# A change to a kernel

A Trainium2 kernel in raw Bass. Each change is traced through the code before it is run; then its result is given, and at the end why.

## The inputs

From the reference program:

~~~python
D_MODEL = 1024
BATCH = 1
SEQ = 256
DEPTH = 1
N_MEM = 256
HEAD_DIM = 64
FOX_HEADS = D_MODEL // HEAD_DIM
FOX_W = FOX_HEADS * HEAD_DIM
SB_HEADS = D_MODEL // HEAD_DIM
SB_W = SB_HEADS * HEAD_DIM
LRU_W = D_MODEL
LRU_BLOCKS = D_MODEL // HEAD_DIM
LRU_BW = LRU_W // LRU_BLOCKS
LRU_CONV = 4
LRU_C = 8.0
MEM_HEADS = 4
MEM_HD = D_MODEL // MEM_HEADS
MEM_W = MEM_HEADS * MEM_HD
N_BRANCH = 4
BRANCH_W = D_MODEL
D_FF = ((8 * D_MODEL // 3 + 255) // 256) * 256
FFN_CONV = 3
Q_BLOCK = 128
EPS = 1e-6
N_IN = 3 * FOX_W + FOX_HEADS + 2 * LRU_W + 3 * SB_W + MEM_W + N_BRANCH * D_MODEL
DEPTH_2 = 2
GRID_W = 64
CTX_LEN = 256
BRANCH_W_2 = 512
NA_HEADS = 8
NA_DH = BRANCH_W_2 // NA_HEADS
NA_WIN_R = 8
NA_WIN_C = 16
DA_HEADS = 4
DA_DH = 64
DA_VD = 2 * DA_DH
DA_QK = DA_HEADS * 2 * DA_DH
GM_GROUPS = 4
GM_CHUNK = 128
GM_GW = BRANCH_W_2 // GM_GROUPS
N_BRANCH_2 = 3
N_EXPERTS = 16
EC_CAPACITY = 2
EXPERT_FF = 1024
ROPE_THETA = 10000.0
ROPE_AXIS = DA_DH // 2
N_MOD = 6
def setup_inputs(seed=0):
    out = dict(first_inputs(seed))
    for name, value in second_inputs(seed + 1).items():
        if name != "x":
            out[name + "_2"] = value
    return out
def setup_inputs(seed=0):
    import zlib
    import numpy as np
    out = dict(_drawn_inputs(seed))
    spreads = {}
    factors = {'attn_norm_g': 5.416,
     'mem_norm_g': 8.0,
     'fox_q_norm_g': 8.0,
     'fox_k_norm_g': 8.0,
     'lru_conv_b': 4.619,
     'lru_b_a': 21.411,
     'lru_b_x': 8.0,
     'mem_q_norm_g': 8.0,
     'mem_k_norm_g': 8.0,
     'b_gate': 8.0,
     'ffn_norm_g': 4.198,
     'ffn_conv_b': 8.0,
     'g_norm1_2': 3.32,
     'g_norm2_2': 4.277,
     'na_rpb_2': 25.742,
     'da_lam_q1_2': 7.172,
     'da_lam_k1_2': 8.0,
     'da_lam_q2_2': 5.335,
     'da_lam_k2_2': 43.196,
     'da_subln_g_2': 25.078,
     'gm_ln_g_2': 5.86,
     'gm_ln_b_2': 8.0,
     'gm_b_s_2': 3.535}
    for name, (base, spread) in spreads.items():
        noise = np.random.default_rng([zlib.crc32(name.encode()), seed]).standard_normal(out[name].shape)
        drawn = base * np.exp(spread * noise) if base else spread * noise
        out[name] = jnp.asarray(drawn.astype(out[name].dtype))
    for name, factor in factors.items():
        out[name] = (out[name] * factor).astype(out[name].dtype)
    return out
~~~

## The kernel

This version passes the check below. Parts that the changes do not touch are left out, as marked.

~~~python
import math
from contextlib import ExitStack
import numpy as np
import concourse.bass as bass
from concourse import mybir
F32 = mybir.dt.float32
F32R = mybir.dt.float32r
ACT = mybir.ActivationFunctionType
ALU = mybir.AluOpType
AX = mybir.AxisListType
P = 128
D = 1024
DC = D // P
T = 256
TT = T // P
HD = 64
HEADS = D // HD
FF = 2816
FC = FF // P
LAYERS = 2
BW = 512
BC = BW // P
NA_HEADS = BW // HD
EXPERTS = 16
CAP = 2 * T // EXPERTS
# ... lines 26 to 30 left out
R = 6
LOAD_TURN = R * 2 // math.gcd(R, 2)
PIECE = 1024
WORDS = 2 * PIECE
AHEAD = 3
NB = 8
CREDIT = 4
WK_WORDS = 20736
TRI = 3 * P
# ... lines 40 to 48 stand in the diff
PAR1 = {}
_at = 0
for _name, _n in (("attn_g", DC), ("mem_g", DC), ("ffn_g", DC), ("fox_q_g", 1), ("fox_k_g", 1),
                  ("mem_q_g", 2), ("mem_k_g", 2), ("conv_w", 4 * DC), ("conv_b", DC), ("b_a", DC),
                  ("b_x", DC), ("lam", DC), ("b_gate", 4 * DC), ("ffn_w", 3 * FC), ("ffn_b", FC),
                  ("b_forget", 1), ("w_forget", DC * 16)):
    PAR1[_name] = (_at, _at + _n)
    _at += _n
# ... lines 57 to 59 left out
for _name, _n in (("g1", DC), ("g2", DC), ("subln", 1), ("b_s", 4), ("lam_q", 2),
                  ("lam_k", 2), ("w_router", DC * 32), ("g_final", DC)):
    PAR2[_name] = (_at, _at + _n)
    _at += _n
N_PAR2 = _at
N_PAR = max(N_PAR1, N_PAR2)
TILE = DC * 512
STREAM_WORDS = (6 + 4 + 6 + 6 + 16 + 2 + FC // 2) * TILE + FC * D \
    + LAYERS * ((12 + 8) * TILE + 3 * 2 * (TILE + BC * 512) + 2 * TILE)
# ... lines 69 to 72 left out
BLOCK = 4 * PIECE
EXPERT_BLOCKS = EXPERT_PIECES // 4
BLOCKS = EXPERTS * EXPERT_BLOCKS
EXPERTS_AT = []
# ... lines 77 to 82 left out
RAW = np.zeros(PIECES + 64, int)
# ... lines 84 to 87 left out
def _mark():
    at = 22 * 4
    def steps(part, slots, split):
        nonlocal at
        for slot in slots:
# ... lines 93 to 100 left out
    for layer in range(LAYERS):
# ... lines 102 to 107 left out
        EXPERTS_AT.append(at)
    assert at == PIECES
_mark()
def _block_places(layer):
# ... lines 112 to 123 stand in the diff
    name = BLOCK_AT[layer][b]
    return sum((l, i) < (layer, b) and BLOCK_AT[l][i] == name for l in range(layer + 1) for i in range(BLOCKS))
def halved_ahead_of(layer, b):
    return sum((l, i) < (layer, b) and halved(l, i) for l in range(layer + 1) for i in range(BLOCKS))
def held_by(layer, b):
    return max((i for i in range(b) if BLOCK_AT[layer][i] == BLOCK_AT[layer][b]), default=None)
SPLIT_AT = [p for p in range(PIECES) if RAW[p] == SPLIT]
SPLIT_NO = np.concatenate([[0], np.cumsum(RAW == SPLIT)])
GPS_LOW = np.zeros(PIECES + 64, bool)
def _mark_low():
# ... lines 134 to 136 left out
    for lo, hi in ((24, 40), (88, 152), *((block + l * layer + 12, block + l * layer + 32) for l in range(LAYERS)),
                   (block + 32, block + 35)):
        GPS_LOW[split[lo:hi]] = True
_mark_low()
class Cursor:
    def __init__(self, who):
# ... lines 143 to 148 left out
        self.turn = 0
# ... lines 150 to 165 left out
    def place(self, g):
        while len(self.places) <= g:
            b = self.ring[self.turn % len(self.ring)]
            self.places.append((b, self.uses[b]))
            self.uses[b] += 1
            self.turn += 1
        return self.places[g]
    def set_ring(self, banks):
# ... lines 174 to 176 left out
        self.ring, self.turn = list(banks), 0
    def next_bank(self):
        if self.g < len(self.places):
            return self.places[self.g]
        b = self.ring[self.turn % len(self.ring)]
# ... lines 182 to 194 left out
def span(i, n):
    return slice(i * n, i * n + n) if isinstance(i, int) else bass.ds(i * n, n)
def build(nc, a, out):
    ctx = ExitStack()
# ... lines 199 to 204 stand in the diff
            hi_place = place.enter_context(nc.sbuf_tensor("hi_place", [P, 2, WORDS], F32))
            A_place = place.enter_context(nc.sbuf_tensor("A_place", [P, 2, DC, 2 * T], F32))
            const = place.enter_context(nc.sbuf_tensor("const", [P, N_CONST], F32))
        ring_lo = ctx.enter_context(nc.sbuf_tensor("ring_lo", [P, R, WORDS], F32R))
        WKR = ctx.enter_context(nc.sbuf_tensor("WKR", [P, WK_WORDS], F32R))
        piece_hi = ctx.enter_context(nc.sbuf_tensor("piece_hi", [P, 4, PIECE], F32R))
        A = ctx.enter_context(nc.sbuf_tensor("A", [P, 2, DC, 2 * T], F32R))
        const_r = ctx.enter_context(nc.sbuf_tensor("const_r", [P, N_CONST], F32R))
        AH, AL = A[:, 0], A[:, 1]
        XT = sb("XT", [P, DC, 2 * T])
        par = sb("par", [P, N_PAR])
        MOD = sb("MOD", [P, LAYERS * MODC, 2])
        ada_par = sb("ada_par", [P, LAYERS * MODC + 2 * DC])
        CS = sb("CS", [P, DC, 32])
        gmod = sb("gmod", [P, DC, 2])
        small = sb("small", [P, 64])
        nvar = sb("nvar", [P, 4])
        idle = sb("idle", [P, 2])
        hvar = sb("hvar", [P, 4, 16])
        ps = ctx.enter_context(nc.psum_tensor("ps", [P, 8, 512], F32))
        def cst(name):
            lo, hi = CONSTS[name]
            return const[:, lo:hi]
        def p1(name, c=0, n=1):
            lo = PAR1[name][0] + c
            return par[:, lo:lo + n]
        def p2(name, c=0, n=1):
            lo = PAR2[name][0] + c
            return par[:, lo:lo + n]
        ident = cst("ident")
        ones = cst("ones")
        sb_eye = const_r[:, CONSTS["causal"][0]:CONSTS["causal"][0] + P]
        sb_mask = const_r[:, CONSTS["sb_mask"][0]:CONSTS["sb_mask"][1]]
        ROWS = const[:, CONSTS["causal"][0]:CONSTS["causal"][0] + 512]
# ... lines 239 to 248 left out
        landed = [sem(f"landed{s}") for s in range(R)]
# ... lines 250 to 254 left out
        block_landed = {name: sem(f"block_landed_{name}") for name in BLOCK_NAMES}
        second_half_landed = sem("second_half_landed")
        block_used = sem("block_used")
        stage_done = sem("stage_done")
        loads = sem("loads")
# ... lines 260 to 365 left out
        def split_hi(act, cur):
            no, slot, at = int(SPLIT_NO[cur.s]), cur.s // 2 % R, cur.s % 2 * PIECE
            act.wait_ge(landed[slot], cur.piece_use(cur.s, 1, 16, 2 * R))
# ... lines 369 to 374 left out
        def split_lo(eng, cur):
            no, slot, at = int(SPLIT_NO[cur.s]), cur.s // 2 % R, cur.s % 2 * PIECE
            eng.wait_ge(hi_done[no % 4], cur.split_use(cur.s, 1))
            to, of, hi = ring_lo[:, slot, at:at + PIECE], ring[:, slot, at:at + PIECE], f32(piece_hi[:, no % 4, :])
            if cur.who == "dve":
                nc.vector.tensor_tensor(to, of, hi, ALU.subtract).then_inc(lo_done[no % 4], 1)
            else:
                nc.gpsimd.tensor_tensor(to, of, hi, ALU.subtract).then_inc(lo_done[no % 4], 1)
# ... lines 383 to 389 left out
        def split_ahead(eng, cur):
            while True:
                while RAW[cur.s] and cur.s < PIECES:
                    cur.s += 1
                if cur.s >= [*EXPERTS_AT, PIECES][cur.base("moe") // EXPERTS] or SPLIT_NO[cur.s] >= SPLIT_NO[cur.p] + AHEAD or cur.s > cur.p + 2 * R - 2:
# ... lines 395 to 404 left out
        def next_piece(eng, cur, n=1):
# ... lines 406 to 413 left out
        def raw_piece(pe, cur):
            slot, at = cur.p // 2 % R, cur.p % 2 * PIECE
            assert RAW[cur.p]
            pe.wait_ge(landed[slot], 16 * (cur.p // (2 * R) + 1))
# ... lines 418 to 423 stand in the diff
                return A_place[:, 1].rearrange("p k t -> p (k t)")
            if name in ("near", "far"):
                return wk({"near": 8192, "far": 12288}[name], BLOCK)
            slot = 2 * int(name[4])
            return ring[:, slot:slot + 2, :].rearrange("p a w -> p (a w)")
        spare_const = const[:, CONSTS["swap"][0]:CONSTS["swap"][0] + WORDS]
        spare_context = XT[:, :, T:2 * T]
        def block_half(pe, layer, b, q, n):
            name = BLOCK_AT[layer][b]
# ... lines 433 to 436 left out
            if name == "spare" and q < 2:
                at = 2 * (2 * q + n)
                return spare_context[:, at:at + 2, :]
            place = spare_const if name == "spare" else block_place(name)
            at = (q - 2 if name == "spare" else q) * PIECE + n * 512
# ... lines 442 to 444 left out
        def piece_of(pe, cur):
            assert RAW[cur.p] == SPLIT
            j, slot, at = int(SPLIT_NO[cur.p]) % 4, cur.p // 2 % R, cur.p % 2 * PIECE
            pe.wait_ge(lo_done[j], cur.split_use(cur.p, 1))
            cur.p += 1
            return piece_hi[:, j, :], ring_lo[:, slot, at:at + PIECE]
        def three(out_, l, r, first, last):
            nc.tensor.matmul(out_, l[0], r[0], start=first, stop=False)
            nc.tensor.matmul(out_, l[0], r[1], start=False, stop=False)
# ... lines 454 to 460 stand in the diff
                pe.wait_ge(bank_free[b], used)
            idle_products(pe, n, ps[:, b, 0:2 * P])
        def bank_parts(pe, cur, parts, turn=False):
            b = cur.bank()
            if cur.taken_before():
                pe.wait_ge(bank_free[b], cur.bank_use())
            for rows, at, n, pairs in parts:
                for k, (l, r) in enumerate(pairs):
                    if turn:
                        last = nc.tensor.transpose(ps[0:rows, b, at:at + n], l, r)
                    else:
                        last = nc.tensor.matmul(ps[0:rows, b, at:at + n], l, r,
                                                start=(k == 0), stop=(k == len(pairs) - 1))
            last.then_inc(bank_full[b], 1)
            cur.g += 1
        def read_bank(eng, cur, mine, op, piece=False):
# ... lines 477 to 485 left out
        def skip_fm(eng, cur, banks, kc=DC):
            for j in range(banks):
                read_bank(eng, cur, False, None, piece=(kc == DC or j % 2 == 1))
        def fm_banks(pe, cur, moving, n, banks, kc=DC, ready=None):
            for c in range(banks):
# ... lines 491 to 493 left out
                for k in range(kc):
                    block = c * kc + k
                    if block % 8 == 0:
                        hi, lo = piece_of(pe, cur)
# ... lines 498 to 500 left out
                    last = three(ps[:, b, 0:n], (hi[:, at], lo[:, at]), moving(k), k == 0, k == kc - 1)
# ... lines 502 to 507 left out
        def tm_piece(pe, cur, t0, tt, j):
            banks = [cur.bank(cur.g + m) for m in range(tt)]
            hi, lo = piece_of(pe, cur)
# ... lines 511 to 527 left out
        def copies(eng, who, cur, dst, banks, n, scale=1.0, func=None, tm=False, first=0, passed=0):
            if tm:
                next_piece(eng, cur, 3 - passed)
            for j in range(first, first + banks):
                def op(bank, j=j):
                    to, src = dst(j), bank[:, 0:n]
                    if len(to.shape) == 3:
                        src = src.rearrange("p (a t) -> p a t", a=to.shape[1])
# ... lines 536 to 540 left out
        def split_x_act(act, cur, groups):
            for src_, hi in groups:
                nc.scalar.activation(hi, src_, ACT.Copy).then_inc(x_hi, 1)
            cur.add("x", len(groups))
        def split_x_dve(dve, cur, groups):
            for n, (src_, hi, lo) in enumerate(groups):
                dve.wait_ge(x_hi, cur.base("x") + n + 1)
                nc.vector.tensor_tensor(lo, src_, f32(hi), ALU.subtract).then_inc(x_lo, 1)
# ... lines 549 to 576 left out
        def att_pe(pe, cur, at, also=lambda slot: None, idle_n=(0, 0)):
# ... lines 578 to 581 left out
            def scores(r):
# ... lines 583 to 587 left out
                for qt in range(2):
                    for a in range(2):
                        pairs = at["qk"](r, a, qt)
# ... lines 591 to 594 left out
            def turn(r, j):
# ... lines 596 to 646 left out
        def att_act(act, cur, steps, at, also=lambda slot: None):
# ... lines 648 to 651 left out
            def exps(r):
# ... lines 653 to 656 left out
                for a in range(2):
                    for qt in range(2):
                        src = t[:, a, qt, :] if at["bias"] else scores_of(r, nk)[:, a, qt, :]
# ... lines 660 to 663 left out
            def copy(r, j):
                act.wait_ge(att_turned, CREDIT + cbase + r * len(chunks) + j + 1)
                act.wait_ge(att_y, CREDIT + base + r)
                if nk > T:
                    dst, src = pt_all[:, chunks[j][0], :, :], ps[:, 4:6, :]
                    dst = dst.rearrange("p (b k) q -> p b (k q)", b=2)
                elif len(chunks[j]) == 2:
                    dst, src = pt_all[:, 0:2, 0:2, :].rearrange("p a k q -> p a (k q)"), ps[:, 4:6, :]
                else:
                    dst, src = pt_all[:, 0, 0:2, :].rearrange("p k q -> p (k q)"), ps[:, 4, :]
                nc.scalar.activation(dst, src, ACT.Copy).then_inc(att_copied, 1)
            def save(r):
                act.wait_ge(att_y, CREDIT + base + r + 1)
                dst, src = at["save"](r)
                nc.scalar.activation(dst, src, ACT.Copy).then_inc(att_saved, 1)
# ... lines 679 to 698 left out
        def att_dve(dve, cur, steps, at, also=lambda slot: None):
# ... lines 700 to 702 left out
            def maxima(r):
# ... lines 704 to 708 left out
                src = scores_of(r, nk)
                if at["bias"]:
                    dve.wait_ge(att_turned, CREDIT + cbase + (r + 1 - t_places(nk)) * nch)
                    at["bias"](r, src, steps, t_of(r, nk), read)
                    src = t_of(r, nk)
                nc.vector.tensor_reduce(nmax[r % 2], src, AX.X, ALU.max, negate=True).then_inc(att_nmax, 1)
# ... lines 715 to 765 left out
        CUM = wk(6400 + 6144 + 2048, 16, TRI)
# ... lines 767 to 778 left out
        def turn_in_read(eng, who, cur, tiles, col0, behind=None):
# ... lines 780 to 846 left out
        def main_norm_act(act, cur, steps, n, shift=None, split=True, streams=None):
# ... lines 848 to 863 left out
        def norm_low_dve(dve, cur, c, st, shift):
            tok = slice(st * T, (st + 1) * T)
            dve.wait_ge(x_hi, cur.base("x") + 1)
            if shift:
                nc.vector.scalar_tensor_tensor(AL[:, c, tok], HF[:, c, tok], shift(c, st), f32(AH[:, c, tok]),
                                               ALU.add, ALU.subtract).then_inc(x_lo, 1)
            else:
                nc.vector.tensor_tensor(AL[:, c, tok], HF[:, c, tok], f32(AH[:, c, tok]), ALU.subtract).then_inc(x_lo, 1)
            cur.add("x", 1)
        def main_norm_dve(dve, cur, steps, n, gain, shift=None, split=True, streams=None, between=lambda: None):
# ... lines 874 to 905 left out
        def norm_ready(pe, cur, n, streams=None):
# ... lines 907 to 911 left out
        def first_banks(pe, cur, moving, n, ready):
# ... lines 913 to 918 left out
            for k in range(DC):
                ready(k)
                at = slice(k * P, (k + 1) * P)
                for g, (hi, lo) in zip(gs, pieces):
                    last = three(ps[:, cur.bank(g), 0:n], (hi[:, at], lo[:, at]), moving(k), k == 0, k == DC - 1)
# ... lines 924 to 927 left out
        def head_norm(parts, chunks, width):
            at, placed = 0, []
            for j, (x, n, gain, post) in enumerate(parts):
                placed.append((x[:, :, 0:n], wk(2048 * j, chunks, n), slice(at, at + n // P), gain, post))
                at += n // P
# ... lines 933 to 939 stand in the diff
        def late_banks(cur, g, late):
            end = cur.g
            cur.g = g
            late()
            assert cur.g == g + TT
            return end
        def head_norm_pe(pe, cur, h, pieces=0, piece=lambda j: None, between=lambda: None, late=None):
# ... lines 947 to 965 left out
            for c in range(h["chunks"]):
# ... lines 967 to 970 left out
                else:
                    rows = lambda m: hvar[:, m, c * P // h["width"] * 2:c * P // h["width"] * 2 + 1].to_broadcast([P, P])
                bank_parts(pe, cur, [(P, m * P, P, [(rows(m), ident)]) for m in range(h["tiles"])], turn=True)
            cur.add("sq", len(h["parts"]))
            cur.add("r", 1)
        def head_norm_act(act, cur, steps, h, after_squares=lambda: None, ahead=lambda: None, between=lambda: None, late=None):
# ... lines 977 to 989 left out
        def qk_written(eng, cur, behind=0):
            for g in (cur.g - behind - 2, cur.g - behind - 1):
                eng.wait_ge(bank_free[cur.bank(g)], cur.bank_use(1, g))
        def head_norm_dve(dve, cur, steps, h, ahead=lambda: None, between=lambda: None, late=None):
# ... lines 994 to 1003 left out
            if h["width"] < P:
                steps(nc.vector.reciprocal(r, r))
                out = HEADS_OUT.rearrange("p m (e d) -> p (m e) d", e=HEADS)
                nc.vector.tensor_copy(out, hvar.rearrange("p m e -> p (m e)").unsqueeze(2).to_broadcast([P, 4 * HEADS, HD])).then_inc(norm_r, 1)
# ... lines 1008 to 1022 left out
        fox_norm = head_norm([(QT, T, lambda c: p1("fox_q_g"), HD ** -0.5), (KT, T, lambda c: p1("fox_k_g"), 1.0)],
                             DC, HD)
# ... lines 1025 to 1033 left out
        def v_pe(pe, cur, kv=0):
# ... lines 1035 to 1047 left out
        def v_read(eng, who, cur, h, passed=0):
            copies(eng, who, cur, lambda j: VT[:, j, h * 512:(h + 1) * 512], TT, 512, tm=True, passed=passed)
        def forget_pe(pe, cur):
            wf = p1("w_forget", 0, DC * 16).rearrange("p (k h) -> p k h", k=DC)
            bank_parts(pe, cur, [(16, 0, T, [(wf[:, k, :], HF[:, k, 0:T]) for k in range(DC)])])
# ... lines 1053 to 1063 left out
        def gates_dve(dve, steps):
            dve.wait_ge(fox_e, 1)
            steps(nc.vector.scalar_tensor_tensor(FG[0:16, 2, :], FG[0:16, 0, :], 0.0, FG[0:16, 1, :],
                                                 ALU.min, ALU.subtract))
            nc.vector.tensor_tensor_scan(FG[0:16, 0, :], FG[0:16, 3, :], FG[0:16, 2, :], 0.0, ALU.mult, ALU.add)\
                .then_inc(fox_cum, 1)
        def forget_pool(pool, cur):
            pool.wait_ge(fox_cum, 1)
# ... lines 1072 to 1084 stand in the diff
            return ps[:, 2 * (r % 2):2 * (r % 2) + 2, 0:TRI]
        fox_pt = wk(ATT_PT, 2, 512)[:, :, 0:TRI]
        later, earlier = slice(0, T), slice(T, TRI)
        def fox_pe(pe, cur, also):
# ... lines 1089 to 1097 left out
            def turn(r):
# ... lines 1099 to 1102 left out
                for a in range(2):
                    for at, block in ((0, 2), (1, 0), (2, 1)):
                        last = nc.tensor.transpose(ps[:, 4 + a, at * P:(at + 1) * P], t[:, a, block * P:(block + 1) * P], ident)
                last.then_inc(att_turned, 1)
            def product(r):
                pe.wait_ge(att_copied, CREDIT + r + 1)
                for k, rows, cols in ((0, slice(0, T), slice(0, T)), (1, slice(P, T), slice(T, TRI))):
# ... lines 1110 to 1117 left out
            for r in range(HEADS // 2):
                turn(r)
                also(2 * r + 1)
                product(r)
                if r + 1 < HEADS // 2:
                    also(2 * r + 2)
                if r + 2 < HEADS // 2:
                    scores(r + 2)
            fox_counts(cur)
        def fox_counts(cur):
            for kind in ("att", "att_c", "att_b"):
                cur.add(kind, HEADS // 2)
        def fox_act(act, cur, also):
# ... lines 1131 to 1140 left out
            for r in range(HEADS // 2):
                act.wait_ge(att_turned, CREDIT + r + 1)
                act.wait_ge(att_y, CREDIT + r)
                nc.scalar.activation(fox_pt, ps[:, 4:6, 0:TRI], ACT.Copy).then_inc(att_copied, 1)
# ... lines 1145 to 1152 left out
        def fox_dve(dve, cur, steps, also):
            def maxima(r):
# ... lines 1155 to 1158 left out
                nc.vector.tensor_tensor(t, fox_ps(r), CUM[:, 2 * r:2 * r + 2, :], ALU.subtract).then_inc(att_read, 1)
# ... lines 1160 to 1209 left out
        def sb_pe(pe, cur):
# ... lines 1211 to 1220 left out
            def turn(r):
# ... lines 1222 to 1249 left out
        def sb_act(act, cur, steps):
# ... lines 1251 to 1262 left out
            for r in range(SB_ROUNDS):
                act.wait_ge(sb_turned, CREDIT + r + 1)
                act.wait_ge(sb_y, CREDIT + r)
                nc.scalar.activation(SB_PT, ps[:, 4:6, 0:TRI], ACT.Copy).then_inc(sb_copied, 1)
# ... lines 1267 to 1272 left out
        def sb_dve(dve, cur, steps):
            flat = lambda x: x.rearrange("p a k -> p (a k)")
            nc.vector.tensor_copy(sb_eye, ident)
            nc.vector.tensor_copy(sb_mask, cst("sb_mask")).then_inc(sb_ready, 1)
# ... lines 1277 to 1325 left out
        def lru_pe(pe, cur):
            for i in range(24):
                sb_piece_pe(pe, cur, i)
                if i < DC:
                    if i == 0:
                        pe.wait_ge(loads, 16 * LOADS["lru_w"])
# ... lines 1332 to 1406 left out
        def merge_pe(pe, cur, branches, kc, n, ada=None):
# ... lines 1408 to 1428 left out
        def mix_lo_pool(pool, cur, n, chunks):
            for c in chunks:
                pool.wait_ge(mix_hi, cur.base("mix") + c + 1)
                nc.gpsimd.tensor_tensor(AL[:, c, 0:n], MIXT[:, c, 0:n], f32(AH[:, c, 0:n]), ALU.subtract).then_inc(mix_lo, 1)
# ... lines 1433 to 1456 left out
        def merge_dve(dve, cur, steps, branches, kc, n, y, ada=None):
# ... lines 1458 to 1467 left out
            for i in range(branches):
                dve.wait_ge(y_hi, cur.base("y") + 1 + i)
                nc.vector.tensor_tensor(yl, y[:, i, :, 0:n], f32(yh), ALU.subtract).then_inc(y_lo, 1)
# ... lines 1471 to 1500 left out
        def out_dve(dve, cur, n, gain=None):
# ... lines 1502 to 1520 left out
        def up_loop(eng, cur, tile_, steps=None, per=0):
# ... lines 1522 to 1573 left out
        def down_read(eng, cur, read, behind=None):
# ... lines 1575 to 1658 left out
        def wide_piece_pe(pe, cur, tt, part):
            hi, lo = piece_of(pe, cur)
# ... lines 1661 to 1675 left out
        def wide_piece_read(eng, who, cur, tt, i, dst):
# ... lines 1677 to 1680 left out
            for j in range(tt // 2):
                def op(bank, j=j):
                    to, src = dst[:, 2 * j:2 * j + 2, cols], bank.rearrange("p (m c) -> p m c", m=2)
# ... lines 1684 to 1693 left out
        def rope_dve(dve, cur, steps, i):
            x = qk3(i, T)[0][:, i % BC, 0:T]
            b, use = cur.bank(), cur.bank_use(1)
            read_bank(dve, cur, True, lambda bank: nc.vector.tensor_tensor(ROT, bank[:, 0:T], cst("sin"), ALU.mult))
            steps(nc.vector.tensor_tensor(x, x, cst("cos"), ALU.mult))
# ... lines 1699 to 1737 left out
                wide_piece_pe(pe, cur, tt, i % 2)
        def gated_read(eng, who, cur, i, tt):
            if i < 8:
                wide_piece_read(eng, who, cur, tt, i % 4, GV if i < 4 else GU)
# ... lines 1742 to 1748 stand in the diff
        def lam_start_dve(dve):
            nc.vector.tensor_tensor(lamp, p2("lam_q", 0, 2), p2("lam_k", 0, 2), ALU.mult).then_inc(lam_prod, 1)
        def lam_dve(dve, cur, steps, lam_init, g):
            dve.wait_ge(bank_free[cur.bank(g)], cur.bank_use(1, g))
            steps(nc.vector.tensor_tensor(nlam, small[:, 59:60], small[:, 58:59], ALU.subtract))
# ... lines 1754 to 1761 left out
        def gmlp_pe(pe, cur, tt, layer, lam_init):
# ... lines 1763 to 1770 left out
            pe.wait_ge(loads, 16 * LOADS["ln"][layer])
            for m in range(tt):
                pe.wait_ge(ln_done, cur.base("ln") + m + 1)
                bank_parts(pe, cur, [(P, g * P, P, [(GWS[:, g, :], GV[:, m, g * P:(g + 1) * P])]) for g in range(4)])
            for m in range(tt):
                g = cur.g - tt
                pe.wait_ge(bank_free[cur.bank(g)], cur.bank_use(1, g))
                bank_parts(pe, cur, [(P, c * P, P, [(GU[:, m, c * P:(c + 1) * P], ident)]) for c in range(BC)], turn=True)
# ... lines 1779 to 1790 left out
        def gmlp_dve(dve, cur, steps, tt, layer, lam_init):
# ... lines 1792 to 1797 left out
            def layer_norm():
                dve.wait_ge(ln_sd, layer + 1)
                steps(nc.vector.reciprocal(var, var))
                dve.wait_ge(loads, 16 * LOADS["ln"][layer])
# ... lines 1802 to 1930 left out
        def route_pool(pool, cur, st):
            for m in range(2 * st):
# ... lines 1933 to 1935 left out
                nc.gpsimd.tensor_tensor(h2_low(st)[:, m, :], H2[m], f32(H2_HI[:, m, :]), ALU.subtract).then_inc(h2_lo, 1)
# ... lines 1937 to 1941 left out
        def route_dve(dve, cur, steps, st, ada):
# ... lines 1943 to 1988 left out
            slots = cst("slots").unsqueeze(1).to_broadcast([P, EXPERTS, CAP])
# ... lines 1990 to 2160 left out
        def scatter_dve(dve, cur, st, layer, behind=lambda c: None):
# ... lines 2162 to 2174 left out
        NORMS = 3 + 2 * LAYERS
        def turn_out_pe(pe, cur, h):
            pe.wait_ge(gained, 4 * (h + 1))
            for m in range(TT):
                bank_parts(pe, cur, [(P, c * P, P, [(GAINED[:, 4 * h + c, m * P:(m + 1) * P], ident)])
                                     for c in range(4)], turn=True)
# ... lines 2181 to 2183 left out
        def final_dve(dve, cur):
# ... lines 2185 to 2188 left out
            scatter_dve(dve, cur, 1, LAYERS - 1, behind)
# ... lines 2190 to 2203 left out
        def final_act(act, cur, steps):
# ... lines 2205 to 2210 left out
            act.wait_ge(bank_free[cur.bank(g + 2)], cur.bank_use(1, g + 2))
            nc.scalar.activation(nvar[:, 0:TT], nvar[:, 0:TT], ACT.Sqrt).then_inc(norm_sd, 1)
            act.wait_ge(rstd_ready, NORMS)
            for h, at in enumerate((g, g + 3)):
# ... lines 2215 to 2222 stand in the diff
        ended = []
        OUT_DONE = [17, 24]
        @block.sync
        def _(sp):
            def load(t, j):
                sp.dma_start(ring[:, j, :], a["stream"][one(t)].rearrange("a p w -> (a p) w")).then_inc(landed[j], 16)
            sp.dma_start(const[:, 0:P], a["const"][:, 0:P]).then_inc(first_loads, 16)
            sp.dma_start(XIN_TM[:, 0:2, :], a["x"].rearrange("a (m p) d -> p (a m) d", p=P)).then_inc(first_loads, 16)
            sp.dma_start(XIN_TM[:, 2:4, :], a["mem"].rearrange("a (m p) d -> p (a m) d", p=P)).then_inc(first_loads, 16)
            sp.dma_start(const[:, P:], a["const"][:, P:]).then_inc(const_load, 16)
            for j in range(R):
                load(j, j)
            def one_load(t):
                q = 2 * (t - R) + 1
                sp.wait_ge(piece_used[q % 4], q // 4 + 1)
                load(t, t % R)
            def run(t, end):
                turns = (end - t) // LOAD_TURN
                with sp.Fori(0, turns) as i:
                    for j in range(LOAD_TURN):
                        q = 2 * (t + j - R) + 1
                        sp.wait_ge(piece_used[q % 4], i * (LOAD_TURN // 2) + (q // 4 + 1))
                        load(i * LOAD_TURN + (t + j), (t + j) % R)
                for u in range(t + turns * LOAD_TURN, end):
                    one_load(u)
            def wait_block_used(layer, b):
                done = EXPERTS * layer + b // EXPERT_BLOCKS
                part = b % EXPERT_BLOCKS // 2
                if b % 2 == 0:
                    sp.wait_ge(block_used, 3 * done + part + 1)
                else:
                    sp.wait_ge((moe_h, moe_g, moe_y)[part], done + 1)
            def wait_ring_used(layer, name):
                for slot in (2 * int(name[4]), 2 * int(name[4]) + 1):
                    held = EXPERTS_AT[layer] // 2 - 1
                    held -= (held - slot) % R
                    q = 2 * held + 1
                    sp.wait_ge(piece_used[q % 4], q // 4 + 1)
            def load_block(layer, b):
                name = BLOCK_AT[layer][b]
                words = a["blocks"][layer, b]
                if name == "spare":
                    sp.dma_start(spare_context, words[:, 0:WORDS].rearrange("p (k t) -> p k t", k=DC)).then_inc(block_landed[name], 16)
                    sp.dma_start(spare_const, words[:, WORDS:BLOCK]).then_inc(second_half_landed, 16)
                elif halved(layer, b):
                    sp.dma_start(block_place(name)[:, 0:WORDS], words[:, 0:WORDS]).then_inc(block_landed[name], 16)
                    sp.dma_start(block_place(name)[:, WORDS:BLOCK], words[:, WORDS:BLOCK]).then_inc(second_half_landed, 16)
                else:
                    sp.dma_start(block_place(name), words).then_inc(block_landed[name], 16)
            def first_blocks(layer, order):
                for b in order:
                    name = BLOCK_AT[layer][b]
                    if name == "hi":
                        sp.wait_ge(stage_done, 4 * OUT_DONE[layer])
                    if name == "near":
                        sp.wait_ge(h2_lo, (4, 6)[layer])
                    if name[:4] == "ring":
                        wait_ring_used(layer, name)
                    load_block(layer, b)
            def blocks(layer, at):
# ... lines 2283 to 2300 stand in the diff
            sp.wait_ge(rows_dve, 2)
            sp.dma_start(rows[:, 1, :], OUT[:, 1, :]).then_inc(stored, 16)
            sp.wait_ge(stored, 32)
        @block.tensor
        def _(pe):
# ... lines 2306 to 2346 left out
            pe.wait_ge(loads, 16 * LOADS["ctx"])
# ... lines 2348 to 2497 left out
        def _(dve):
# ... lines 2499 to 2539 left out
            dve.wait_ge(loads, 16 * LOADS["par"][0])
            gmod_dve(dve, steps, "g1", 1)
            barrier(dve, cur)
            for layer in range(LAYERS):
# ... lines 2544 to 2549 left out
                dve.wait_ge(loads, 16 * LOADS["nab"][layer])
# ... lines 2551 to 2580 left out
                if layer == LAYERS - 1:
                    final_dve(dve, cur)
                else:
                    scatter_dve(dve, cur, n // T, layer)
                    split_ahead(dve, cur)
                    dve.wait_ge(loads, 16 * LOADS["par"][layer + 1])
# ... lines 2587 to 2591 left out
        def _(pool):
# ... lines 2593 to 2598 left out
            pool.dma_start(par[:, 0:N_PAR1], a["par1"]).then_inc(loads, 16)
            pool.wait_ge(loads, 16 * LOADS["start"])
# ... lines 2601 to 2607 left out
            pool.dma_start(LW, a["lru_w"]).then_inc(loads, 16)
            pool.wait_ge(loads, 16 * LOADS["lru_w"])
# ... lines 2610 to 2613 left out
            lows(pool, cur)
            mix_lo_pool(pool, cur, T, range(DC))
            pool.dma_start(CTX_TM, a["ctx"].rearrange("a (m p) d -> p (a m) d", p=P)).then_inc(loads, 16)
            squares_pool(pool, cur, steps, SQ_OUT, T)
# ... lines 2618 to 2627 stand in the diff
                pool.dma_start(NAB.rearrange("p a b c t -> p (a b c t)"), a["na_bias"][layer]).then_inc(loads, 16)
                barrier(pool, cur)
                lows(pool, cur)
                pool.wait_ge(loads, 16 * (n_loads + 1))
                barrier(pool, cur)
                pool.dma_start(GWS, a["w_s"][layer]).then_inc(loads, 16)
                pool.dma_start(GLN[:, 0, :], a["ln_g"][layer].partition_broadcast(P)).then_inc(loads, 16)
                pool.dma_start(GLN[:, 1, :], a["ln_b"][layer].partition_broadcast(P)).then_inc(loads, 16)
                lows(pool, cur)
                pool.wait_ge(loads, 16 * (n_loads + 4))
# ... lines 2638 to 2650 left out
                n_loads += 4
                if layer < LAYERS - 1:
                    pool.dma_start(par[:, 0:N_PAR2], a["par2"][layer + 1]).then_inc(loads, 16)
                    n_loads += 1
                    pool.wait_ge(loads, 16 * n_loads)
                squares_pool(pool, cur, steps, SQ_BACK, n)
                if layer < LAYERS - 1:
# ... lines 2658 to 2663 left out
def _stream(x):
    parts = []
    blocks = np.zeros((LAYERS, BLOCKS, P, BLOCK), np.float32)
    def put(w):
        parts.append(w.reshape(P, -1))
    def tm(w, lo, hi):
        w = _rows(w)
        for c in range(lo, hi, 512):
            put(w[:, :, c:c + 512])
    def fm(w, lo, hi):
        w = _rows(w)[:, :, lo:hi]
# ... lines 2675 to 2707 left out
    for l in range(LAYERS):
# ... lines 2709 to 2724 left out
        for e in range(EXPERTS):
            for i, name in enumerate(("w_e1_2", "w_e3_2", "w_e2_2")):
                w = _rows(x[name][l, e]).reshape(P, 2, BLOCK)
                for h in range(2):
                    blocks[l, EXPERT_BLOCKS * e + 2 * i + h] = w[:, h]
    assert sum(w.shape[1] for w in parts) == STREAM_WORDS, (sum(w.shape[1] for w in parts), STREAM_WORDS)
    stream = np.zeros((N_SLOTS, P, WORDS), np.float32)
# ... lines 2732 to 2736 left out
            at, w = at + n, w[:, n:]
    return stream, blocks
def _constants():
    i = np.arange(P)
# ... lines 2741 to 2748 stand in the diff
    c["sb_mask"] = np.concatenate([np.zeros((P, P)), strict, np.full((P, 1), -NEG), strict, np.zeros((P, 1))], axis=1)
    start = np.zeros((P, 2, SB))
    start[:, :, [T - 1, TRI]] = 1.0
    c["sb_start"] = start
    f = i % 64
    inv = (np.float32(10000.0) ** (-np.arange(0, 32, 2, dtype=np.float32) / np.float32(32))).astype(np.float32)
    place = np.where((f < 32)[:, None], (t // GRID)[None, :], (t % GRID)[None, :]).astype(np.float32)
    ang = place * inv[f % 16][:, None]
    c["cos"], c["sin"] = np.cos(ang), np.sin(ang)
    swap = np.zeros((P, P))
    for p in range(P):
        first = p % 32 < 16
# ... lines 2761 to 2770 stand in the diff
    return const
def _params(table, values, n):
    par = np.zeros((P, n), np.float32)
    for name, (lo, hi) in table.items():
        v = values[name]
        par[:v.shape[0], lo:hi] = v.reshape(v.shape[0], -1)
    return par
def _layout(x):
    const = _constants()
# ... lines 2780 to 2782 left out
    par1 = dict(attn_g=_chunks(x["attn_norm_g"][0]), mem_g=_chunks(x["mem_norm_g"][0]),
# ... lines 2784 to 2789 left out
                b_forget=x["b_forget"][0].reshape(16, 1), w_forget=_rows(w_in[:, 3 * D:3 * D + HEADS]))
    lru_w = np.zeros((P, 2, DC, P), np.float32)
    for g, name in enumerate(("lru_w_a", "lru_w_x")):
        for b in range(16):
            o = 64 * (b % 2)
            lru_w[o:o + 64, g, b // 2, o:o + 64] = x[name][0, b]
    both = np.stack([_chunks(x["c_2"][0]), _chunks(x["c_ctx_2"])], axis=2)
    par2 = []
    q = np.arange(T)
# ... lines 2799 to 2802 left out
    na = np.full((LAYERS, P, 8, 2, T), NEG, np.float32)
    for l in range(LAYERS):
# ... lines 2805 to 2812 left out
    stream, blocks = _stream(x)
    return {
        "stream": stream, "blocks": blocks, "x": x["x"], "mem": x["mem"], "ctx": x["ctx_2"], "const": const,
        "ada_par": np.concatenate([_chunks(b) for b in x["b_ada_2"]] + [both.reshape(P, 2 * DC)], axis=1),
        "par1": _params(PAR1, par1, N_PAR1), "par2": np.stack(par2), "lru_w": lru_w,
        "na_bias": na.reshape(LAYERS, P, -1), "w_s": np.ascontiguousarray(x["gm_w_s_2"].transpose(0, 3, 1, 2)),
        "ln_g": x["gm_ln_g_2"], "ln_b": x["gm_ln_b_2"],
    }
# ... lines 2821 to 2827 stand in the diff
        arrays[f"in_{name}"] = v
        aps[name] = nc.dram_tensor(f"in_{name}", v.shape, mybir.dt.from_np(v.dtype), kind="ExternalInput").ap()
    aps["cum_scratch"] = nc.dram_tensor("cum_scratch", (HEADS, T), F32).ap()
    out = nc.dram_tensor("out_0", (1, T, D), F32, kind="ExternalOutput").ap()
# ... lines 2832 to 2834 left out
~~~

## The check

Each version is built for the chip and then run in the instruction-level simulator with its race detector on. The run must end, and the outputs must be finite and agree with the reference within bounds. A version can fail by a data race, a semaphore race, a deadlock, NaN or inf, wrong values, a read of memory that it has not written, or a refusal by the build. The simulator fills memory that was never written with NaN and refuses most reads of bytes that still belong to an earlier tile.

## Change 1, to the kernel above

~~~diff
--- before.py
+++ after.py
@@ -40,9 +40,9 @@
 SB = TRI + 2
 CONSTS = {}
 _at = 0
-for _name, _n in (("ident", P), ("tri", P), ("ones", P), ("swap", P), ("causal", 2 * P),
+for _name, _n in (("ident", P), ("ones", 2), ("swap", P), ("causal", 2 * P),
                   ("sb_mask", SB), ("sb_start", 2 * SB), ("cos", T), ("sin", T),
-                  ("slots", CAP), ("head_sum", DC * 16)):
+                  ("slots", CAP), ("head_sum", 2)):
     CONSTS[_name] = (_at, _at + _n)
     _at += _n
 N_CONST = _at
@@ -112,12 +112,12 @@
     oldest = EXPERTS_AT[layer] // 2 % R
     pairs = [f"ring{((oldest + 1) // 2 + j) % 3}" for j in range(3)]
     if layer == 0:
-        once, turn = ["hi", "far", *pairs, "near"], ["hi", "far", *pairs]
+        once, turn = ["extra", "hi", "far", "near", *pairs], ["extra", "hi", "far", *pairs]
     else:
-        once, turn = [*pairs, "hi", "far", "near", "a1", "spare"], [*pairs, "hi", "far", "a1"]
+        once, turn = ["extra", *pairs, "hi", "near", "far", "a1", "spare"], ["extra", *pairs, "hi", "far", "a1"]
     return once + [turn[i % len(turn)] for i in range(BLOCKS - len(once))]
 BLOCK_AT = [_block_places(layer) for layer in range(LAYERS)]
-BLOCK_NAMES = ("hi", "far", "near", "a1", "spare", "ring0", "ring1", "ring2")
+BLOCK_NAMES = ("extra", "hi", "far", "near", "a1", "spare", "ring0", "ring1", "ring2")
 def halved(layer, b):
     return b == BLOCKS - 1 or BLOCK_AT[layer][b] == "spare"
 def transfers_into(layer, b):
@@ -199,6 +199,7 @@
     with ctx:
         sb = lambda name, shape: ctx.enter_context(nc.sbuf_tensor(name, shape, F32))
         sem = lambda name: ctx.enter_context(nc.semaphore(name))
+        extra = sb("extra", [P, BLOCK])
         with ExitStack() as place:
             ring = place.enter_context(nc.sbuf_tensor("ring", [P, R, WORDS], F32))
             WK = place.enter_context(nc.sbuf_tensor("WK", [P, WK_WORDS], F32))
@@ -418,6 +419,8 @@
             cur.p += 1
             return ring[:, slot, at:at + PIECE]
         def block_place(name):
+            if name == "extra":
+                return extra[:, :]
             if name == "hi":
                 return hi_place[:, :, :].rearrange("p a w -> p (a w)")
             if name == "a1":
@@ -454,7 +457,8 @@
             return nc.tensor.matmul(out_, l[1], r[0], start=False, stop=last)
         def idle_products(pe, n, out_):
             for _ in range(n):
-                nc.tensor.matmul(out_, ident, const[:, 0:2 * P], start=True, stop=True)
+                nc.tensor.matmul(out_.rearrange("p (a t) -> p a t", a=2), ident, ident.unsqueeze(1).to_broadcast([P, 2, P]),
+                                 start=True, stop=True)
         def idle_bank(pe, cur, n):
             b, used = cur.next_bank()
             if used:
@@ -933,7 +937,7 @@
             return dict(parts=placed, tiles=at, chunks=chunks, width=width, cols=2 * max(chunks * P // width, 1) if width >= P else HEADS)
         def head_sums(h, c):
             if h["width"] < P:
-                return cst("head_sum")[:, 18 * c:18 * c + 2], 2 * c, True, True
+                return cst("head_sum"), 2 * c, True, True
             head = c * P // h["width"]
             return ones[:, 0:2], 2 * head, c * P % h["width"] == 0, (c + 1) * P % h["width"] == 0
         ROWS_AHEAD = NB - TT
@@ -1072,13 +1076,14 @@
             pool.dma_start(a["cum_scratch"], FG[0:16, 0, :]).then_inc(loads, 16)
             pool.wait_ge(loads, 16 * LOADS["cum_out"])
             src = a["cum_scratch"].rearrange("h t -> (h t)").partition_broadcast(P).rearrange("p (h t) -> p h t", h=HEADS)
-            pool.dma_start(CUM[:, :, 0:T], src).then_inc(loads, 16)
-            pool.dma_start(CUM[:, :, T:TRI], src[:, :, 0:P]).then_inc(loads, 16)
+            for h in range(0, HEADS, 4):
+                pool.dma_start(CUM[:, h:h + 4, 0:T], src[:, h:h + 4, :]).then_inc(loads, 16)
             pool.wait_ge(loads, 16 * LOADS["cum_in"])
-            mask = cst("causal").unsqueeze(1).to_broadcast([P, 4, 2 * P])
+            mask = cst("causal")[:, 0:P].unsqueeze(1).to_broadcast([P, 4, P])
             for h in range(0, HEADS, 4):
-                c = CUM[:, h:h + 4, P:TRI]
-                nc.gpsimd.tensor_tensor(c, c, mask, ALU.subtract)
+                c = CUM[:, h:h + 4, :]
+                nc.gpsimd.tensor_tensor(c[:, :, T:TRI], c[:, :, 0:P], mask, ALU.subtract)
+                nc.gpsimd.tensor_tensor(c[:, :, P:T], c[:, :, P:T], mask, ALU.subtract)
         def fox_t(r):
             return wk((0, 1024, 4096, 5120)[r % 4], 2, TRI)
         def fox_ps(r):
@@ -1742,7 +1747,7 @@
         lamp = small[:, 56:58]
         def lam_pe(pe, cur):
             pe.wait_ge(lam_prod, cur.base("lam") * 2 + 1)
-            bank_parts(pe, cur, [(P, 0, 2, [(ones, lamp)])])
+            bank_parts(pe, cur, [(P, 0, 2, [(ones[:, 0:1].to_broadcast([P, P]), lamp)])])
             cur.add("lam", 1)
         def lam_act(act, cur):
             read_bank(act, cur, True, lambda bank: nc.scalar.activation(small[:, 58:60], bank[:, 0:2], ACT.Exp))
@@ -2215,8 +2220,8 @@
                 act.wait_ge(bank_full[cur.bank(at)], cur.bank_use(1, at))
                 nc.scalar.activation(OUT[:, 0, h * 512:(h + 1) * 512], ps[:, cur.bank(at), :], ACT.Copy,
                                      scale=nvar[:, 0:1]).then_inc(rows_act, 1)
-        LOADS = {"start": 1, "cum_out": 2, "cum_in": 4, "lru_w": 5, "ctx": 6}
-        LOADS["par"] = [7 + 5 * l for l in range(LAYERS)]
+        LOADS = {"start": 1, "cum_out": 2, "cum_in": 6, "lru_w": 7, "ctx": 8}
+        LOADS["par"] = [9 + 5 * l for l in range(LAYERS)]
         LOADS["nab"] = [LOADS["par"][l] + 1 for l in range(LAYERS)]
         LOADS["ln"] = [LOADS["par"][l] + 4 for l in range(LAYERS)]
         block = ctx.enter_context(nc.Block())
@@ -2283,18 +2288,23 @@
                 for b in range(at, BLOCKS):
                     wait_block_used(layer, held_by(layer, b))
                     load_block(layer, b)
-            run(R, EXPERTS_AT[0] // 2 - 10)
-            first_blocks(0, [0, 1])
+            run(R, EXPERTS_AT[0] // 2 - 20)
+            load_block(0, 0)
+            run(EXPERTS_AT[0] // 2 - 20, EXPERTS_AT[0] // 2 - 10)
+            first_blocks(0, [1, 2])
             run(EXPERTS_AT[0] // 2 - 10, EXPERTS_AT[0] // 2)
-            first_blocks(0, [5, 2, 3, 4])
-            blocks(0, 6)
+            first_blocks(0, [3, 4, 5, 6])
+            blocks(0, 7)
             for t in range(EXPERTS_AT[0] // 2, EXPERTS_AT[0] // 2 + R):
                 name = f"ring{t % R // 2}"
                 wait_block_used(0, max(b for b in range(BLOCKS) if BLOCK_AT[0][b] == name))
                 one_load(t)
-            run(EXPERTS_AT[0] // 2 + R, EXPERTS_AT[1] // 2)
-            first_blocks(1, [0, 1, 2, 3, 4, 6, 7, 5])
-            blocks(1, 8)
+            run(EXPERTS_AT[0] // 2 + R, EXPERTS_AT[0] // 2 + 3 * R)
+            wait_block_used(0, max(b for b in range(BLOCKS) if BLOCK_AT[0][b] == "extra"))
+            load_block(1, 0)
+            run(EXPERTS_AT[0] // 2 + 3 * R, EXPERTS_AT[1] // 2)
+            first_blocks(1, [1, 2, 3, 4, 6, 7, 8, 5])
+            blocks(1, 9)
             rows = out.rearrange("a (m p) d -> p (a m) d", p=P)
             sp.wait_ge(rows_act, 2)
             sp.dma_start(rows[:, 0, :], OUT[:, 0, :]).then_inc(stored, 16)
@@ -2618,10 +2628,10 @@
             barrier(pool, cur)
             barrier(pool, cur)
             pool.dma_start(par[:, 0:N_PAR2], a["par2"][0]).then_inc(loads, 16)
-            pool.wait_ge(loads, 16 * 7)
+            pool.wait_ge(loads, 16 * LOADS["par"][0])
             squares_pool(pool, cur, steps, SQ_DOWN, 2 * T)
             barrier(pool, cur)
-            n_loads = 7
+            n_loads = LOADS["par"][0]
             for layer in range(LAYERS):
                 n = T if layer == LAYERS - 1 else 2 * T
                 assert n_loads == LOADS["par"][layer], (n_loads, layer)
@@ -2741,8 +2751,7 @@
     t = np.arange(T)
     c = {}
     c["ident"] = np.eye(P)
-    c["tri"] = (i[:, None] >= i[None, :])
-    c["ones"] = np.ones((P, P))
+    c["ones"] = np.ones((P, 2))
     row = (i[:, None] + P * np.arange(2)[None, :])
     c["causal"] = np.tile(np.where(i[None, :] <= i[:, None], 0.0, NEG), (1, 2))
     strict = np.where(i[None, :] < i[:, None], 0.0, NEG)
@@ -2761,10 +2770,7 @@
         swap[p + 16 if first else p - 16, p] = -1.0 if first else 1.0
     c["swap"] = swap
     c["slots"] = np.broadcast_to(np.arange(CAP), (P, CAP))
-    hs = np.zeros((P, DC, 16))
-    for k in range(DC):
-        hs[i, k, 2 * k + i // HD] = 1.0
-    c["head_sum"] = hs
+    c["head_sum"] = i[:, None] // HD == np.arange(2)[None, :]
     const = np.zeros((P, N_CONST), np.float32)
     for name, (lo, hi) in CONSTS.items():
         const[:, lo:hi] = np.asarray(c[name], np.float32).reshape(P, -1)
@@ -2821,7 +2827,7 @@
 def kernel(**inputs):
     import concourse.bacc as _bacc
     from concourse.bass_utils import run_bass_kernel_spmd as _run
-    nc = _bacc.Bacc("TRN2", target_bir_lowering=False, num_devices=1)
+    nc = _bacc.Bacc("TRN2", target_bir_lowering=False, num_devices=1, dynamic_dma_scratch_size=2048)
     arrays, aps = {}, {}
     for name, v in _layout({k: np.asarray(v) for k, v in inputs.items()}).items():
         v = np.ascontiguousarray(v)
~~~

### Trace

1. Hunks in order.
 - CONSTS: `tri` goes, `ones` becomes 2 columns, `head_sum` 2.
 - `_block_places`/`BLOCK_NAMES`: new place `extra`; the turns grow to 6 (layer 0) and 7 (layer 1).
 - `extra = sb("extra", [P, BLOCK])`, and its `block_place` branch.
 - `idle_products`: moving operand is ident broadcast twice.
 - `head_sums`: one shared 2-column table.
 - `forget_pool`: four CUM DMAs of 4 heads; columns T:TRI computed on GpSimd.
 - `lam_pe`: stationary operand is a broadcast column.
 - LOADS moves up by 2; `7` becomes `LOADS["par"][0]`.
 - SP order: `load_block(0, 0)` and `load_block(1, 0)` early, indices shifted.
 - `_constants` follows; `dynamic_dma_scratch_size=2048`.

2. New const layout: ident 0–128, ones 128–130, swap 130–258, causal 258–514, sb_mask 514–900, sb_start 900–1672, cos 1672–1928, sin 1928–2184, slots 2184–2216, head_sum 2216–2218. Does `spare_const`, 2048 words from swap, reach slots? It ends at 2178, inside sin. Formerly it ran 384–2432, with slots at 2438. Slots, ones and ident survive; ROWS and sb_eye keep their offsets from causal.

3. Old head_sum columns `18*c:18*c+2` were chunk c, heads 2c and 2c+1, one where i//64 is 0 or 1. That is the new table for every c. Both halves of causal were one tile, so `[:, 0:P]` holds the same mask.

4. `ones[:, 0:1].to_broadcast([P, P])` has partitions from dim 0 and a zero step along the free dim; `rows(m)` already feeds PE a zero-step operand. The idle product is [P,2,P] on both sides, fp32, 256 columns in one bank. It reads only ident, which the first const DMA brings. `tri` has no other use in the printed lines; unseen lines cannot be checked.

5. Space, in words: extra 4096, ring 12288, WK 20736, hi_place 4096, A_place 8192, const 2218, XT 4096, par 343, MOD 192 and ada_par 112 (MODC taken as 48), CS 256, gmod 16, small 64, nvar 4, idle 2, hvar 64. Sum 56775, or 227100 bytes. The Trainium skill gives 224 KiB active per partition on trn2, less the descriptor scratch: 229376 − 2048 = 227328. Slack is at most 228 bytes. Rounding each tensor to 32 bytes adds 68, to 64 bytes 164; both are below 228. The old total, 212236 against about 212,800, is consistent. The aliases after `place` closes keep their sizes. The sum stays below 227328 if the granularity is no coarser; a 128-byte one would add 484.

6. Is 2048 bytes of scratch too small? Descriptors are 16 bytes, so about 128 per engine ring. The old 16-head CUM load made 2048 runs, 128 per engine plus completion. A 4-head load makes 512, so 32 plus one. Context rows make 16 per engine; the other Pool loads have one or a few runs per partition. The four CUM loads total 132 if none has drained; each alone fits, and descriptors drain independently of Pool's later wait.

7. CUM values. Old: T:TRI loaded with keys 0..127, then P:TRI minus the mask pair. New: T:TRI = columns 0:P minus mask, then P:T minus mask. Columns 0:P stay plain. The results are equal. GpSimd works partition by partition in SBUF, and its two writes touch disjoint columns. `wait_ge(loads, 16 * LOADS["cum_in"])` stands before the first read. The signal to later readers was never on these instructions; the caller's lines are left out.

8. Count of loads: par 1, cum out 2, four CUM 3–6, lru 7, ctx 8, par2 9. In layer 0, nab is 10 and ln 13; n_loads is 9+4 = 13, then 14 for the next par, equal to 9+5. The assert holds, and the waits on the printed path name the new counts.

9. Layer 0 blocks: 0 extra, 1 hi, 2 far, 3 near, 4–6 ring pairs, then 7 extra, 8 hi, 9 far, 10–12 pairs, 13 extra. `blocks(0, 7)`: b=7 waits for block 0 (`block_used` ≥ 1), b=8 for block 1, b=13 for block 7 (`moe_h` ≥ 2). Middle: b=49 extra waits for 43. End: b=95, `ring`, waits for 89. Holders are always earlier in PE order, so no cycle forms. Near is read at block 3 instead of 5 and still loads after `h2_lo` ≥ 4.

10. Layer 1: 0 extra, 1–3 pairs, 4 hi, 5 near, 6 far, 7 a1, 8 spare. The order `[1, 2, 3, 4, 6, 7, 8, 5]` is pairs, hi, far, a1, spare, near, as before. b=9 waits for 0, b=10 for 1, b=16 for 9. The halved blocks are 8 and 95; 95 falls on turn index 86 % 7 = 2, a ring pair, never spare.

11. `load_block(0, 0)` writes bytes nobody held. For `load_block(1, 0)`, the last layer-0 extra is 7+84 = 91: done 15, part 0, odd, so the wait is `moe_h` ≥ 16, after PE has read 91. Layer 0 put 16 transfers on its semaphore, and `transfers_into` counts both layers. The wait cannot block the 2R ring loads before it. The added splits of `run` keep q mod 4 per slot: six slots advance q by 12, three counts.

12. Could the first ring load after layer 0 let ACT write `piece_hi` over a live hi block? Layer 0's last blocks are hi 92, far 93, pairs 94 and 95, and pair[2] at 90. If EXPERTS_AT[0]//2 % 6 is odd, the first refill belongs to pair[2] and waits only `block_used` ≥ 46. Stream totals suggest an odd value: 474 pieces less 76 or 124 gives 199 or 175. Formerly pair[2] ended at block 95, so its landing implied hi was finished; now it does not.

13. What remains is ACT's own order. `split_ahead` stops at EXPERTS_AT until `cur.base("moe")` has passed the layer's experts, so ACT must first finish its expert-15 work. If that includes a wait on `moe_g` or `moe_y`, blocks 92 and 93 are already read. ACT's expert lines are left out, so this stays a possible ordering gap, not a shown failure.

14. Weighing: operands, counts, sources and places agree, and no printed line gives a certain fault. The riskiest new access is the refill of `extra` for layer 1, closed by `wait_block_used(0, max(...))` before `load_block(1, 0)`. Residual risks are the hi place after block 90 and the slack of at most 228 bytes. The forecast is a pass, with a data race as the runner-up.

Verdict before the run: it passes the check (chance of passing: 70 in 100).

### Result

The version passed the check. It also gave the right result on a Trainium2 chip.

## Why change 1 passed

A near version failed with a data race:

~~~text
RaceCondition: Single-core race (core 0)
WRITE(const) without proper synchronization with prior op READ(const) which is PE instruction #11652, but this WRITE is only synchronized with PE instructions through #11649. The current op is SDMA packets on HWDGE queue of SP (qSPDynamicHW) engines 0,1,2,3,4,5,6,7,8,9,10,11,12,13,14,15 (#346 on engine 0).
Prior Instruction I-14190 :  PE Matmult out=[dt.float32@ps_set+512:[[4096, 128], [1, 256]]] in=[dt.float32@const_set:[[2218, 128], [1, 256]], dt.float32@const_set:[[2218, 128], [1, 128]]] start_tensor_calc=True stop_tensor_calc=True tile_size=(128, 128) tile_position=(0, 0) 
[cut]
~~~

From that version to this one:

~~~diff
--- before.py
+++ after.py
@@ -458,5 +458,6 @@
         def idle_products(pe, n, out_):
             for _ in range(n):
-                nc.tensor.matmul(out_, ident, const[:, 0:2 * P], start=True, stop=True)
+                nc.tensor.matmul(out_.rearrange("p (a t) -> p a t", a=2), ident, ident.unsqueeze(1).to_broadcast([P, 2, P]),
+                                 start=True, stop=True)
         def idle_bank(pe, cur, n):
             b, used = cur.next_bank()
~~~

The weak place is the shifted `const` table. With `tri` gone and `ones` two columns wide, `swap` starts at column 130, so `spare_const` covers columns 130 to 2177. SP's `load_block` overwrites it with the second half of a weight block in layer 1; `first_blocks` has no wait of its own for "spare", only those made earlier for other places.

The near version kept `const[:, 0:2 * P]` in `idle_products`. That read columns 0 to 255, and 126 of them, 130 to 255, now belong to `spare_const`. The message names this: the prior PE Matmult reads `const_set` with `[1, 256]`, the WRITE comes from SP's queue, and SP is synchronized with PE only through #11649, while the read is #11652.

This version reads `ident.unsqueeze(1).to_broadcast([P, 2, P])`: columns 0 to 127 twice, outside the DMA's target, with the same 256 output columns. In the kernel before the change `swap` began at 384, so the 256-column read ended below `spare_const` and needed no wait. The rule comes from the message: a write must be ordered after an earlier read of the same bytes.

The trace in hindsight. The forecast was right. Step 4 decided it: the idle product "reads only ident"; with step 2's place for `swap` (130 to 258) that closes the risk. The two were not joined: no step says that the old 256-column operand would now cross into `spare_const`, and step 14 names the refill of `extra` as riskiest instead. The sums recount: 2218 columns (the message's row size agrees), 56775 words, 227100 bytes.

Step 5 assumed MODC and the allocator's granularity, step 6 guessed how the descriptor rings drain, and steps 12 and 13 rest on left-out lines. The pass settles the space, and for the simulator the ring demand and the ordering doubt over the `hi` place; the chip result was right too.

To carry over. When a constant table is repacked and part of it is later overwritten as spare room, check every read by raw column range, even one whose values do not matter, against the new range that the DMA overwrites.
